# Two layers of GLA, forgetting, differential and block attention with RMS norms

A Trainium2 kernel in Tile, and a series of changes to it. Each change is traced through the code, then its result is given.

The kernel runs a fixed plan of weight steps: each step loads a slab into `raw`, splits it into F32R `hi` and `lo` parts, and multiplies it with the split activations into PSUM. Finished blocks go to `done` callbacks that evacuate PSUM and append generator tasks, and `tick` advances those tasks between weight steps. Tasks share work tiles through the `Slots` free lists and wait for each other through keys in `ready`. The `gla` task builds gate decays from a small projection, forms scores at seven block levels within each 128-row half, and adds a cross-half term through `px` and `sx`. Row scales come from `first_rms` for layer 0 and `row_stats` for layer 1, and semaphores derived from tile accesses order the engines.

## The inputs

The reference program's inputs, by name, type and shape:

~~~text
x: float32 [1, 256, 2048]
norm_g: float32 [2, 2048]
w_in: float32 [2, 2048, 7700]
fox_fb: float32 [2, 4]
diff_lam: float32 [2, 4, 64]
diff_norm_g: float32 [2, 128]
gla_wa2: float32 [2, 16, 256]
gla_ba: float32 [2, 256]
gla_norm_g: float32 [2, 128]
w_out: float32 [2, 2048, 2048]
final_norm_g: float32 [2048]
~~~

## The kernel

This version passes the check below. Parts that the changes do not touch are left out, as marked.

~~~python
import math
from collections import deque
from contextlib import ExitStack
from functools import partial
import ml_dtypes
import numpy as np
import concourse.bass as bass
import concourse.tile as tile
from concourse import mybir
from concourse._compat import with_exitstack
F32 = mybir.dt.float32
F32R = mybir.dt.float32r
BF16 = mybir.dt.bfloat16
U8 = mybir.dt.uint8
AF = mybir.ActivationFunctionType
OP = mybir.AluOpType
AX = mybir.AxisListType
P = 128
SEQ = 256
D = 2048
DEPTH = 2
KT = D // P
H = 4
HD = 128
GW = 512
EPS = 1e-6
GLA_LEVELS = (64, 32, 16, 8, 4, 2, 1)
NL = len(GLA_LEVELS)
GLA_TAU = 16.0
NEG = -1.0e30
RAW_BUFS = 4
PART_BUFS = 4
WARM = 8
HALVED = 3
X_AT = (24, 28, 32, 36)
T4 = 10
T2 = 6
LANDS = 4
STEP_W = 1024
PART_W = 1088
DIFF_HALF = 8
MOBA_HALF = 16
SEGMENTS = (
# ... lines 44 to 48 left out
COL = {}
# ... lines 50 to 53 left out
D_IN = _off
TYPES = {"f": np.float32, "b": ml_dtypes.bfloat16}
# ... lines 56 to 58 left out
    def put(name, a, kind="f"):
        parts = tables[kind]
        at[name] = (sum(x.shape[1] for x in parts), a.shape[1])
        parts.append(np.ascontiguousarray(a, TYPES[kind]))
# ... lines 63 to 79 left out
CONST, CAT = _constants()
def _blocks():
    def whole(name):
        return [(COL[name], 512)]
    def block(w, l, cols, kind="rows", groups=(0, 1, 2, 3)):
        kts = [g * 4 + i for g in groups for i in range(4)]
        n = sum(z for _, z in cols)
        return {"w": w, "l": l, "cols": cols, "n": n, "kind": kind, "kts": kts, "per": 4 if n * 4 <= STEP_W else 2}
# ... lines 88 to 107 left out
_BLOCKS = _blocks()
LAYER = 20
FIRST = tuple(l * LAYER + i for l in range(DEPTH) for i in range(3))
# ... lines 111 to 125 left out
def in_steps(w_in, w_out):
    w, flat = {"w_in": w_in, "w_out": w_out}, []
    for s in _steps():
        b = _BLOCKS[s["block"]]
        for_kt = [np.concatenate([w[b["w"]][b["l"], k * P:(k + 1) * P, c:c + n] for c, n in b["cols"]], 1) for k in s["kts"]]
        flat.append(np.stack(for_kt, 1).reshape(-1))
    return np.concatenate(flat)
def bcast_rows(ap1d, offset, n):
    return bass.AP(tensor=ap1d.tensor, offset=ap1d.offset + offset, ap=[[0, P], [1, n]])
class Costed:
    def __init__(self, eng, fixed, per):
        self.eng, self.fixed, self.per, self.us = eng, fixed, per, 0.0
    def __getattr__(self, name):
        f = getattr(self.eng, name)
        def call(*args, **kw):
            n = max(int(np.prod(a.shape[1:])) for a in args if hasattr(a, "shape"))
            self.us += self.fixed + self.per * n
            return f(*args, **kw)
        return call
class Slots:
    def __init__(self, pool, name, n, **kw):
        self.pool, self.name, self.kw = pool, name, kw
        self.free = deque(range(n))
        self.held = {}
    def get(self, shape, dt=F32):
        i = self.free.popleft()
        t = self.pool.tile(shape, dt, name=f"{self.name}{i}", tag=f"{self.name}{i}", bufs=1)
        self.held[id(t)] = (i, t)
        return t
    def take(self, shape, dt=F32):
        while not self.free:
            yield
        return self.get(shape, dt)
    def put(self, *tiles):
        for t in tiles:
            self.free.append(self.held.pop(id(t))[0])
# ... lines 162 to 179 left out
):
    nc = tc.nc
    v_ = Costed(nc.vector, 0.06, 1.05e-3)
    a_ = Costed(nc.scalar, 0.22, 0.88e-3)
    g_, t_ = nc.gpsimd, nc.tensor
    cp = ctx.enter_context(tc.tile_pool(name="cp", bufs=1))
    big = ctx.enter_context(tc.tile_pool(name="big", bufs=1))
    wst = ctx.enter_context(tc.tile_pool(name="wst", bufs=1))
    wk = ctx.enter_context(tc.tile_pool(name="wk", bufs=1))
    sm = ctx.enter_context(tc.tile_pool(name="sm", bufs=4))
    mm = ctx.enter_context(tc.tile_pool(name="mm", bufs=2, space=bass.MemoryType.PSUM))
    sd = ctx.enter_context(tc.tile_pool(name="sd", bufs=1, space=bass.MemoryType.PSUM))
    dr = ctx.enter_context(tc.tile_pool(name="dr", bufs=1, space=bass.MemoryType.DRAM))
    ctx.enter_context(tc.manual_schedule())
    s4 = Slots(wk, "four", T4)
    s2 = Slots(wk, "two", T2)
    s8 = Slots(wk, "eight", 1)
    sgs = Slots(wk, "gate", 2)
    side = Slots(sd, "side", 2)
    far = Slots(dr, "far", 6)
    def take_side():
        return (yield from side.take([P, 1024]))
    tasks = []
    ready = set()
    env = {}
    left = {"v": 0.0, "a": 0.0, "pe": 0.0}
    def tick(limited=True):
        moved = False
        for t in list(tasks):
            if limited and (v_.us > left["v"] or a_.us > left["a"]):
                break
            moved = True
            try:
                next(t)
            except StopIteration:
                tasks.remove(t)
        return moved
    def until(key):
        while key not in ready:
            yield
    def matmul(out, lhsT, rhs, start, stop, tiles=1):
        left["pe"] += int(np.prod(rhs.shape[1:])) * (4 if lhsT.dtype == F32 else 1) / 2400.0 / tiles
        t_.matmul(out, lhsT, rhs, start=start, stop=stop)
    def transpose(out, src):
        left["pe"] += 0.109
        t_.transpose(out, src, ident)
    def spawn(task):
        box = []
        def run():
            box.append((yield from task))
        tasks.append(run())
        return box
    def joined(box):
        while not box:
            yield
        return box[0]
    def turned(pool, srcs, drop):
        x = sum(z.shape[2] for z in srcs)
        t = yield from pool.take([P, x * P])
        to, at = t.rearrange("p (j x r) -> p j x r", j=4, r=32), 0
        for z in srcs:
            v_.transpose(to[:, :, at:at + z.shape[2]], z)
            at += z.shape[2]
        drop()
        yield
# ... lines 245 to 247 left out
        yield
        g_.dma_start(t, d.rearrange("j c i f -> (j c) (i f)"))
        far.put(d)
        for _ in range(LANDS):
            yield
        return t, t.rearrange("p (i x r) -> p x i r", i=4, r=32)
    def squares(rows):
        return [rows.rearrange("p m (h j c) -> p j (m h) c", j=4, c=32)]
    def in_squares(t):
        return t.rearrange("p x (i r) -> p x i r", r=32)
    def put_in_order(pool, t, v, scale=1.0):
        z = yield from s4.take([P, v.shape[1], P])
        a_.activation(in_squares(z), v, AF.Copy, scale=scale)
        pool.put(t)
        return z
    ct = cp.tile([P, CONST["f"].shape[1]], F32, name="ct")
    ngt = cp.tile([P, DEPTH, KT], F32, name="ngt")
    xs = big.tile([P, 2, D], F32, name="xs")
    def cst(name):
        o, n = CAT[name]
        return ct[:, o:o + n]
    ident = cst("ident")
    since = [cst("after"), cst("upto")]
    heads = cst("heads")
    masks = cp.tile([P, NL, 64], U8, name="masks")
    fb = cp.tile([P, DEPTH, H], F32, name="fb")
    dng = cp.tile([P, DEPTH], F32, name="dng")
    gng = cp.tile([P, DEPTH], F32, name="gng")
    wa = cp.tile([17, DEPTH, 256], F32, name="wa")
    ones_r = cp.tile([P, P], F32R, name="ones_r")
    neg_b = cp.tile([P, P], BF16, name="neg_b")
    neg4 = neg_b[:, None, :].to_broadcast([P, H, P])
    halfpow = cp.tile([P, 8], F32, name="halfpow")
    at17 = cp.tile([17, SEQ], F32, name="at17")
    lam = cp.tile([P, DEPTH], F32, name="lam")
    ls2 = cp.tile([P, DEPTH, 2], F32, name="ls2")
    tq = cp.tile([P, 2, NL, 2, 64], F32, name="tq")
    one = cp.tile([P, 1], F32, name="one")
    zeros = s4.get([P, 512], BF16)
    nc.vector.memset(zeros, 0.0)
    nc.vector.memset(halfpow, -0.5)
    nc.vector.memset(one, 1.0)
    def keep_warm(n):
        warm = side.get([P, 1024])
        for _ in range(n):
            t_.matmul(warm[:, :512], zeros[:, :P], zeros, start=True, stop=True)
        side.put(warm)
    keep_warm(WARM)
    nc.scalar.activation(halfpow, halfpow, AF.Copy)
    nc.vector.memset(at17, 1.0)
    def constants():
        yield from until(("h", 0, 3))
        nc.scalar.dma_start(wa[0:16], gla_wa2.rearrange("l r e -> r l e"))
        nc.scalar.dma_start(wa[16:17].rearrange("p l e -> p (l e)"), gla_ba.rearrange("(o l) e -> o (l e)", o=1))
        yield
        c, n = CAT["masks"]
        mb = s4.get([P, n], BF16)
        nc.scalar.dma_start(mb, const_b[:, c:c + n])
        yield
        c, n = CAT["neg"]
        nc.scalar.dma_start(neg_b, const_b[:, c:c + n])
        nc.scalar.dma_start(gng, gla_norm_gt)
        nc.scalar.dma_start(fb.rearrange("p l h -> p (l h)"), bcast_rows(fox_fb, 0, DEPTH * H))
        yield
        lamt = s2.get([P, DEPTH, 4, 64])
        nc.scalar.dma_start(lamt.rearrange("p l a d -> p (l a d)"), bcast_rows(diff_lam, 0, DEPTH * 256))
        nc.scalar.dma_start(dng, diff_norm_gt)
        yield
        v_.tensor_copy(masks.rearrange("p l t -> p (l t)"), mb)
        v_.tensor_scalar(ones_r, ident, 0.0, 1.0, op0=OP.mult, op1=OP.add)
        s4.put(mb)
        ready.add("constants")
        yield
        lp = s2.get([P, DEPTH, 2, 64])
        for l in range(DEPTH):
            v_.tensor_mul(lp[:, l], lamt[:, l, 0:4:2], lamt[:, l, 1:4:2])
            v_.tensor_reduce(ls2[:, l], lp[:, l], axis=AX.X, op=OP.add)
        s2.put(lp, lamt)
        yield
        a_.activation(ls2, ls2, AF.Exp)
        yield
        for l in range(DEPTH):
            li = 0.8 - 0.6 * math.exp(-0.3 * l)
            v_.scalar_tensor_tensor(lam[:, l:l + 1], ls2[:, l, 0:1], li, ls2[:, l, 1:2], op0=OP.add, op1=OP.subtract)
            v_.tensor_scalar(dng[:, l:l + 1], dng[:, l:l + 1], 1.0 - li, None, op0=OP.mult)
    hTp = big.tile([P, KT, 2, SEQ], F32R, name="hTp")
    hT = [hTp[:, :, 0], hTp[:, :, 1]]
    mT = [big.tile([P, KT, SEQ], F32R, name="mTh"), big.tile([P, KT, SEQ], F32R, name="mTl")]
    def before_pow(ss, n, inv):
        t = sm.tile([P, 8], F32, name="pw")
        v_.tensor_scalar(t[:, :n], ss, inv, EPS, op0=OP.mult, op1=OP.add)
        return t[:, :n]
    def power(dst, t, n):
        g_.tensor_tensor(dst, t, halfpow[:, :n], op=OP.pow)
    def hi_of(hi, src, scale=1.0):
        a_.activation(hi, src, AF.Copy, scale=scale)
    def lo_of(lo, src, hi):
        v_.tensor_sub(lo, src, hi.bitcast(F32))
    def square_sum(parts, m, c, i):
        junk = s2.get([P, 512])
        n = c.stop - c.start
        a_.activation(junk[:, :n], xs[:, m, c], AF.Square, accum_out=parts[:, m, i:i + 1])
        s2.put(junk)
    def split_x(z, l, chunk):
        t = yield from s4.take([P, 4, SEQ])
        for k in range(4):
            a_.activation(t[:, k].rearrange("p (m i r) -> p m i r", m=2, r=32), z[:, k::4], AF.Copy,
                          scale=ngt[:, l, chunk * 4 + k:chunk * 4 + k + 1])
        yield
        hi, lo = (h[:, chunk * 4:chunk * 4 + 4] for h in hT)
        hi_of(hi, t)
        yield
        lo_of(lo, t, hi)
        s4.put(t)
        ready.add(("h", l, chunk))
    def make_hT(l, chunk, parts):
        yield
        c = slice(chunk * 512, chunk * 512 + 512)
        rows = [xs[:, m, c].rearrange("p (k j c) -> p j k c", j=4, c=32) for m in range(2)]
        box = spawn(turned(s4, rows, lambda: None))
        yield
        for m in range(2):
            square_sum(parts, m, c, chunk)
        ready.add(("sq", l, chunk))
        t, z = yield from joined(box)
        yield from split_x(z, l, chunk)
        s4.put(t)
    def row_stats(l, parts):
        for c in range(4):
            yield from until(("sq", l, c))
        yield
        ss = sm.tile([P, 2], F32, name="ssum", bufs=2)
        v_.tensor_reduce(ss, parts[:, :, 0:4], axis=AX.X, op=OP.add)
        t = before_pow(ss, 2, 1.0 / D)
        r = sm.tile([P, 2], F32, name="rstd", bufs=2)
        power(r, t, 2)
        env["r", l] = r
        ready.add(("r", l))
    def rows_of(l, ps, dst, func=AF.Copy):
        r = env["r", l]
        for m in range(2):
            a_.activation(dst[:, m], ps[m], func, scale=r[:, m:m + 1])
    def split_group(l, gi, t):
        hi, lo = (z[:, gi * 4:gi * 4 + 4].rearrange("p h (m t) -> p m h t", m=2) for z in mT)
        src = t.rearrange("p (m h) t -> p m h t", m=2)
        hi_of(hi, src)
        yield
        lo_of(lo, src, hi)
        s4.put(t)
        ready.add(("m", l, gi))
    def gated_rows(o, ops, rs, sg):
        mixed = yield from s4.take([P, 2, GW])
        for m in range(2):
            for h in range(H):
                a_.activation(mixed[:, m, h * P:(h + 1) * P], o[:, m, h], AF.Copy, scale=rs[:, m, h:h + 1])
            yield
        side.put(ops)
        v_.tensor_mul(mixed, mixed, sg)
        sgs.put(sg)
        yield
        return mixed
    def finish_rows(l, gi, o, ops, scale, sg, g):
# ... lines 410 to 412 left out
        ss = sm.tile([P, 2, H], F32, name="ssh")
# ... lines 414 to 419 left out
        rs = sm.tile([P, 2, H], F32, name="rsh")
# ... lines 421 to 426 left out
        t, v = yield from turned(s4, squares(mixed), lambda: s4.put(mixed))
        z = yield from put_in_order(s4, t, v, g)
        yield
        yield from split_group(l, gi, z)
    def log_sigmoid(dst, xin, e):
        a_.activation(e, xin, AF.Abs)
        a_.activation(e, e, AF.Exp, scale=-1.0)
        a_.activation(e, e, AF.Ln, bias=1.0)
        yield
        v_.scalar_tensor_tensor(dst, xin, 0.0, e, op0=OP.min, op1=OP.subtract)
    def gla_first(l, ps):
        r = env["r", l]
        an = sm.tile([P, 2, 16], F32, name="an", bufs=2)
        sg = sgs.get([P, 2, GW])
        env["gla_sg", l] = sg
        for m in range(2):
            a_.activation(an[:, m], ps[m][:, 0:16], AF.Copy, scale=r[:, m:m + 1])
            a_.activation(sg[:, m, :332], ps[m][:, 16:], AF.Silu, scale=r[:, m:m + 1])
        tasks.append(gla(l, an))
    def gla_qk(l, ps):
        t = s4.get([P, 2, GW])
        rows_of(l, ps, t)
        tasks.append(gla_turn(l, t))
    def gla_turn(l, t):
        yield
        own = yield from s2.take([P, 2, H, 64])
        q, k = (t[:, :, i * 256:(i + 1) * 256].rearrange("p m (h d) -> p m h d", h=H) for i in range(2))
        for m in range(2):
            v_.tensor_mul(own[:, m], q[:, m], k[:, m])
        dgs = sm.tile([P, 2, H], F32, name="dgs", bufs=2)
        v_.tensor_reduce(dgs, own, axis=AX.X, op=OP.add)
        s2.put(own)
        env["dgs", l] = dgs
        yield
# ... lines 461 to 463 left out
    def gla_gate(l, ps):
        r, sg = env["r", l], env["gla_sg", l]
        vn = s4.get([P, 2, GW])
        fx = sm.tile([P, 2, H], F32, name="fx", bufs=2)
        for m in range(2):
            a_.activation(fx[:, m], ps[m][:, 180:184], AF.Copy, scale=r[:, m:m + 1])
            a_.activation(sg[:, m, 332:], ps[m][:, :180], AF.Silu, scale=r[:, m:m + 1])
            a_.activation(vn[:, m, :164], ps[m][:, 184:], AF.Copy, scale=r[:, m:m + 1])
        env["fox_v", l] = vn
        env["forget", l] = Forget()
        tasks.append(fox_forget(l, fx, env["forget", l]))
    def gla_v(l, ps):
        r8 = sm.tile([P, 2], F32, name="r8", bufs=2)
        v_.tensor_scalar(r8, env["r", l], 0.125, None, op0=OP.mult)
        vn = s4.get([P, 2, GW])
        for m in range(2):
            a_.activation(vn[:, m], ps[m], AF.Copy, scale=r8[:, m:m + 1])
        env["gla_v", l] = vn
        ready.add(("gla_v", l))
    def gla(l, an):
        yield from until("constants")
        ps = yield from take_side()
        for m in range(2):
            transpose(ps[0:16, m * P:(m + 1) * P], an[:, m])
        yield
        v_.tensor_copy(at17[0:16], ps[0:16, 0:256])
        side.put(ps)
        yield
        al = yield from take_side()
        for pair in range(2):
            matmul(al[:, pair * SEQ:(pair + 1) * SEQ], wa[:, l, pair * P:(pair + 1) * P], at17, True, True)
        yield
        e = yield from s2.take([P, 512])
        gl = yield from s2.take([P, 2, SEQ])
        yield from log_sigmoid(gl.rearrange("p a t -> p (a t)"), al[:, :512], e)
        s2.put(e)
        side.put(al)
        yield
        F = yield from s2.take([P, 2, 2, P])
        for pair in range(2):
            for m in range(2):
                v_.tensor_tensor_scan(F[:, pair, m], one.to_broadcast([P, P]), gl[:, pair, m * P:(m + 1) * P], 0.0,
                                      op0=OP.mult, op1=OP.add)
        s2.put(gl)
        yield from until(("gla_qk", l))
        qkT = env["gla_qk", l]
        dgs = env["dgs", l].rearrange("p m h -> p (m h)")
        sT = yield from s4.take([P, 2, H, P])
        for c in range(8):
            a_.activation(sT[:, c // 4, c % 4], ident, AF.Copy, scale=dgs[:, c:c + 1])
        sx = yield from s2.take([P, H, P])
        for pair in range(2):
            ee = yield from s8.take([P, 2, NL + 1, P])
            for i, h in enumerate(GLA_LEVELS):
                f = F[:, pair].rearrange("p m (b two h) -> p m b two h", two=2, h=h)
                z = ee[:, :, i].rearrange("p m (b two h) -> p m b two h", two=2, h=h)
                mid = f[:, :, :, 0, h - 1:h].to_broadcast([P, 2, 64 // h, h])
                v_.tensor_sub(z[:, :, :, 0], mid, f[:, :, :, 0])
                v_.tensor_sub(z[:, :, :, 1], f[:, :, :, 1], mid)
                if i % 3 == 2:
                    yield
            v_.tensor_sub(ee[:, 0, NL], F[:, pair, 0, P - 1:].to_broadcast([P, P]), F[:, pair, 0])
            yield
            a_.activation(ee[:, 0], ee[:, 0], AF.Exp, scale=1.0 / GLA_TAU)
            a_.activation(ee[:, 1, :NL], ee[:, 1, :NL], AF.Exp, scale=1.0 / GLA_TAU)
            a_.activation(ee[:, 1, NL], F[:, pair, 1], AF.Exp, scale=1.0 / GLA_TAU)
            yield
            def half(z, h, second):
                return z.rearrange("p m (b two h) -> p m b two h", two=2, h=h)[:, :, :, second]
            qv, kv = (qkT.rearrange("p (m c) t -> p c m t", m=2)[:, c] for c in (pair, 2 + pair))
            for i, h in enumerate(GLA_LEVELS):
                for hh in range(2):
                    rows = slice(hh * 64, hh * 64 + 64)
                    v_.tensor_mul(tq[rows, :, i, hh].rearrange("p m (b h) -> p m b h", h=h), half(ee[rows, :, i], h, 1),
                                  half(qv[rows], h, 1))
                if i == 3:
                    yield
            yield
            for i, h in enumerate(GLA_LEVELS):
                dst = half(ee[:, :, i], h, 0)
                v_.tensor_mul(dst, dst, half(kv, h, 0))
            yield
            v_.tensor_mul(ee[:, 0, NL], ee[:, 0, NL], kv[:, 0])
            v_.tensor_mul(ee[:, 1, NL], ee[:, 1, NL], qv[:, 1])
            yield
            for m in range(2):
                pcs = yield from take_side()
                pc = pcs.rearrange("p (l x c) -> p l x c", l=NL + 1, x=2)
                for i in range(NL):
                    matmul(pc[:, i], ee[:, m, i], tq[:, m, i], True, True)
                yield
                for i, h in enumerate(GLA_LEVELS):
                    if h >= 32:
                        for k in range(0, P, 2 * h):
                            a_.activation(sT[k:k + h, m, pair * 2:pair * 2 + 2, k + h:k + 2 * h],
                                          pc[k:k + h, i, :, k // 2:k // 2 + h], AF.Copy)
                        continue
                    dst = sT[:, m, pair * 2:pair * 2 + 2].rearrange("p x (b two h) -> p x b two h", two=2, h=h)[:, :, :, 1]
                    src = pc[:, i].rearrange("p x (b h) -> p x b h", h=h)
                    mk = masks[:, i].rearrange("p (b h) -> p b h", h=h)[:, None].to_broadcast([P, 2, 64 // h, h])
                    v_.copy_predicated(dst, mk, src)
                side.put(pcs)
            px = yield from take_side()
            for hh in range(2):
                rows = slice(hh * 64, hh * 64 + 64)
                matmul(px[:, hh * 512:hh * 512 + P], ee[rows, 0, NL], ee[rows, 1, NL], True, True, tiles=2)
            s8.put(ee)
            yield
            a_.activation(sx[:, pair * 2:pair * 2 + 2], px.rearrange("p (h t) -> p h t", h=2)[:, :, :P], AF.Copy)
            side.put(px)
        s4.put(qkT)
        s2.put(F)
        yield from until(("gla_v", l))
        yield
        vn = env["gla_v", l]
        ops = yield from take_side()
        o = ops.rearrange("p (m h d) -> p m h d", m=2, h=H)
        for h in range(H):
            matmul(o[:, 0, h], sT[:, 0, h], vn[:, 0, h * P:(h + 1) * P], True, True)
        for h in range(H):
            matmul(o[:, 1, h], sT[:, 1, h], vn[:, 1, h * P:(h + 1) * P], True, False)
            matmul(o[:, 1, h], sx[:, h], vn[:, 0, h * P:(h + 1) * P], False, True)
        s4.put(sT, vn)
        s2.put(sx)
        yield
        yield from finish_rows(l, 3, o, ops, None, env["gla_sg", l], gng[:, l:l + 1])
    def softmax_part(m, qT, kT, rows, scale, su, forget=None):
        ps = yield from take_side()
        S = ps.rearrange("p (j h s) -> p j h s", j=2, h=H)
        for kt in range(m + 1):
# ... lines 594 to 596 left out
            for h in range(H):
                matmul(dst[:, h], qT[rows, m * H + h], kT[1][rows, kt * H + h],
                       forget is None, forget is None or h == H - 1)
        yield
        v_.tensor_add(S[:, m], S[:, m], neg4)
        mx = sm.tile([P, H], F32, name="mx")
# ... lines 603 to 606 left out
        nb = sm.tile([P, H], F32, name="nb")
        v_.tensor_scalar(nb, mx, -scale, None, op0=OP.mult)
        yield
        if m == 0:
            p = yield from s2.take([P, H, P])
        else:
            p = yield from s4.take([P, H, 2, P])
# ... lines 614 to 620 left out
    def turned_p(p, m, drop):
        if m == 0:
            return turned(s2, [p.rearrange("p h (j c) -> p j h c", c=32)], drop)
        return turned(s4, [p.rearrange("p h a (j c) -> p j (h a) c", c=32)], drop)
    def attend(l, gi, name, qT, kT, forget=None):
        su = sm.tile([P, 2, H], F32, name="su")
        rs = sm.tile([P, 2, H], F32, name="rs")
        boxes = []
        for m, pool in enumerate((s2, s4)):
            p = yield from softmax_part(m, qT, kT, slice(0, P), HD ** -0.5, su, forget)
            if m:
                s4.put(qT, kT[0])
# ... lines 633 to 635 left out
            for h in range(H):
                a_.activation(p[:, h], p[:, h], AF.Copy, scale=rs[:, m, h:h + 1])
            yield
            boxes.append(spawn(turned_p(p, m, partial(pool.put, p))))
# ... lines 640 to 648 left out
        for h in range(H):
            v0, v1 = (vn[:, j, h * P:(h + 1) * P] for j in range(2))
            matmul(o[:, 0, h], v0, p0[:, h], True, True)
            matmul(o[:, 1, h], v0, p1[:, 2 * h], True, False)
            matmul(o[:, 1, h], v1, p1[:, 2 * h + 1], False, True)
        s2.put(t0)
        s4.put(t1, vn)
        yield
# ... lines 657 to 662 left out
    def rows_product(pt, vn):
        ops = yield from take_side()
        o = ops.rearrange("p (m h d) -> p m h d", m=2, h=H)
        for h in range(H):
            matmul(o[:, 0, h], pt[0][:, h], vn[:, 0, h * P:(h + 1) * P], True, True)
        for h in range(H):
            matmul(o[:, 1, h], pt[1][:, h], vn[:, 0, h * P:(h + 1) * P], True, False)
            matmul(o[:, 1, h], pt[2][:, h], vn[:, 1, h * P:(h + 1) * P], False, True)
        return o, ops
    class Forget:
        def __init__(self):
            self.fg = []
        def __call__(self, dst, kt):
            matmul(dst, ones_r, self.fg[0][:, kt], True, False)
            matmul(dst, ones_r, self.fg[1][:, kt], False, False)
        def release(self):
            s4.put(*self.fg)
    def fox_v(l, ps):
        r, vn = env["r", l], env["fox_v", l]
        for m in range(2):
            a_.activation(vn[:, m, 164:], ps[m], AF.Copy, scale=r[:, m:m + 1])
        ready.add(("fox_v", l))
    def fox_forget(l, fx, forget):
        yield
        v_.tensor_add(fx, fx, fb[:, l, None, :].to_broadcast([P, 2, H]))
        e = sm.tile([P, 2, H], F32, name="fe", bufs=2)
        f = sm.tile([P, 2, H], F32, name="f", bufs=2)
# ... lines 690 to 692 left out
        fh = sm.tile([P, 2, H], F32R, name="fh", bufs=2)
        fl = sm.tile([P, 2, H], F32R, name="fl", bufs=2)
# ... lines 695 to 706 left out
    def fox(l):
        yield from until(("fox_q", l))
        yield from until(("fox_k", l))
        yield from until(("forget", l))
        yield
        yield from attend(l, 0, "fox", env["fox_q", l], env["fox_k", l], env["forget", l])
# ... lines 713 to 729 left out
        def turn(l, t):
            yield
            if half:
                yield from rotate(t)
            z, v = yield from turned(s4, squares(t), lambda: s4.put(t))
            if name.endswith("_q"):
                env[name, l] = yield from put_in_order(s4, z, v)
            else:
                env[name, l] = z, v
            ready.add((name, l))
        def done(l, ps):
            t = s4.get([P, 2, GW])
            rows_of(l, ps, t)
            tasks.append(turn(l, t))
            if then:
                tasks.append(then(l))
        return done
    def gate_rows(name, turn):
        def turns(l, sg):
            yield
            env[name, l] = yield from turned(s4, squares(sg), lambda: sgs.put(sg))
            ready.add((name, l))
        def done(l, ps):
            sg = sgs.get([P, 2, GW])
            rows_of(l, ps, sg, AF.Silu)
            if turn:
                tasks.append(turns(l, sg))
                return
            env[name, l] = sg
            ready.add((name, l))
        return done
    def rows_v(name):
        def done(l, ps):
            vn = s4.get([P, 2, GW])
            rows_of(l, ps, vn)
            env[name, l] = vn
            ready.add((name, l))
        return done
    def diff(l):
# ... lines 769 to 773 left out
        su = [sm.tile([P, 2, H], F32, name="su") for _ in range(2)]
        def product(dst, i, h, m, kt):
            rows = slice(i * 64, i * 64 + 64)
            matmul(dst, qT[rows, m * H + h], kT[1][rows, kt * H + h], True, True, tiles=2)
        def least(S, n, axis):
            mx = sm.tile([P, n], F32, name=f"mx{n}")
            v_.tensor_reduce(mx, S, axis=axis, op=OP.max)
            nb = sm.tile([P, n], F32, name=f"nb{n}")
            v_.tensor_scalar(nb, mx, -scale, None, op0=OP.mult)
            return nb
        ps = yield from take_side()
        S = ps.rearrange("p (i h s) -> p i h s", i=2, h=H)
# ... lines 786 to 805 left out
        T = [z.rearrange("p (j h s) -> p j h s", j=2, h=H) for z in pair]
# ... lines 807 to 827 left out
        rs = [sm.tile([P, 2, H], F32, name="rs") for _ in range(2)]
        for i in range(2):
            v_.reciprocal(rs[i], su[i])
        c = sm.tile([P, 2, H], F32, name="nr")
# ... lines 832 to 854 left out
    def moba(l):
        yield from until(("moba_q", l))
        yield from until(("moba_k", l))
        yield
        yield from attend(l, 2, "moba", env["moba_q", l], env["moba_k", l])
    fng = {}
    def residual(chunk):
        def done(l, ps):
            c = slice(chunk * 512, chunk * 512 + ps[0].shape[1])
            for m in range(2):
                v_.tensor_add(xs[:, m, c], ps[m], xs[:, m, c])
            if chunk == 0:
                env["parts", l + 1] = sm.tile([P, 2, 5], F32, name="parts", bufs=2)
                if l + 1 < DEPTH:
                    tasks.append(row_stats(l + 1, env["parts", l + 1]))
            if l + 1 < DEPTH:
                tasks.append(make_hT(l + 1, chunk, env["parts", l + 1]))
            else:
                tasks.append(final_part(chunk, c))
        return done
    def final_part(chunk, c):
# ... lines 876 to 886 left out
        if chunk == 3:
            yield
            base = sm.tile([P, 2], F32, name="base", bufs=1)
# ... lines 890 to 892 left out
    def final_rows(m, ps):
        parts = env["parts", DEPTH]
        c = slice(D - 256, D)
        v_.tensor_add(xs[:, m, c], ps, xs[:, m, c])
        square_sum(parts, m, c, 4)
        t = sm.tile([P, 1], F32, name="tf", bufs=2)
        v_.tensor_scalar(t, parts[:, m, 4:5], 1.0 / D, env["base"][:, m:m + 1], op0=OP.mult, op1=OP.add)
        v_.tensor_mul(xs[:, m, c], xs[:, m, c], fng[3][:, 256:])
        r = sm.tile([P, 1], F32, name="rf", bufs=2)
        power(r, t, 1)
        rows = out[0, m * P:(m + 1) * P, :]
        a_.activation(xs[:, m, 1280:], xs[:, m, 1280:], AF.Copy, scale=r)
        nc.scalar.dma_start(rows[:, 1280:], xs[:, m, 1280:])
        for i in range(2):
            q = slice(i * 640, (i + 1) * 640)
            v_.tensor_scalar(xs[:, m, q], xs[:, m, q], r, None, op0=OP.mult)
            nc.sync.dma_start(rows[:, q], xs[:, m, q])
    dones = []
    for l in range(DEPTH):
        dones += [(l, f) for f in (
            gla_first, gla_qk, gla_gate, gla_v, by_rows("fox_q"), by_rows("fox_k", fox), fox_v, gate_rows("fox_g", True),
            by_rows("diff_q", None, "rope_d", DIFF_HALF, 64), by_rows("diff_k", diff, "rope_d", DIFF_HALF, 64),
            gate_rows("diff_g", False),
            by_rows("moba_q", None, "rope_m", MOBA_HALF, HD), by_rows("moba_k", moba, "rope_m", MOBA_HALF, HD),
            rows_v("diff_v"), gate_rows("moba_g", True), rows_v("moba_v"),
            residual(0), residual(1), residual(2), residual(3),
        )]
    dones.append((DEPTH - 1, None))
    blocks = []
    for i, (z, (l, f)) in enumerate(zip(_BLOCKS, dones)):
# ... lines 923 to 926 left out
    for z in _steps():
        b = blocks[z["block"]]
        plan.append({**z, "block": b, "need": {(b["need"], b["l"], k // 4) for k in z["kts"]}})
    xts = []
    def load_x(a, b):
        if a % 4 == 0:
            xts.append(s4.get([P, 4, SEQ]))
        nc.sync.dma_start(xts[a // 4][:, a % 4:(b - 1) % 4 + 1], xt[:, a:b])
    def load(i):
        s = plan[i]
        if i == 0:
            g_.dma_start(ngt, norm_gt)
            load_x(0, 2)
        if i < 24 and i % 6 == 0 and i:
            load_x(i // 6 * 4, i // 6 * 4 + 4)
        per, n = s["block"]["per"], s["block"]["n"]
        raw = wst.tile([P, STEP_W], F32, name="raw", bufs=RAW_BUFS)
        raw = raw[:, :per * n]
        s["raw"] = raw.rearrange("p (j c) -> p j c", j=per)
        src = weights[s["at"]:s["at"] + P * per * n].rearrange("(p c) -> p c", p=P)
        if i < HALVED:
            (nc.sync if i else nc.scalar).dma_start(raw[:, :n], src[:, :n])
# ... lines 949 to 953 left out
    def xt_hi(kt):
        src, g = xts[kt // 4][:, kt % 4], ngt[:, 0, kt:kt + 1]
        if kt < 2:
            v_.tensor_scalar(hT[0][:, kt], src, g, None, op0=OP.mult)
        else:
            hi_of(hT[0][:, kt], src, g)
    def xt_lo(kt):
        v_.scalar_tensor_tensor(hT[1][:, kt], xts[kt // 4][:, kt % 4], ngt[:, 0, kt:kt + 1], hT[0][:, kt].bitcast(F32),
                                op0=OP.mult, op1=OP.subtract)
    def split_xt(kts):
        for kt in kts:
            xt_hi(kt)
        for kt in kts:
            xt_lo(kt)
        if kts[-1] % 4 == 3:
            ready.add(("h", 0, kts[-1] // 4))
    def first_rms():
        def fold(t):
            for n in (2, 1):
                v_.tensor_add(t[:, 0:n], t[:, 0:n], t[:, n:2 * n])
        for c in range(4):
            yield from until(("h", 0, c))
            a_.activation(xts[c], xts[c], AF.Square)
            if c in (1, 2):
                v_.tensor_add(xts[0], xts[0], xts[c])
                s4.put(xts[c])
            if c > 1:
                fold(xts[0 if c == 2 else 3])
        yield
        yield
        ps = side.get([P, 1024])
        for m in range(2):
            for c in (0, 3):
                matmul(ps[:, m:m + 1], xts[c][:, 0, m * P:(m + 1) * P], one, c == 0, c == 3)
        t = before_pow(ps[:, 0:2], 2, 1.0 / D)
        side.put(ps)
        s4.put(xts[0], xts[3])
        r = sm.tile([P, 2], F32, name="rstd", bufs=2)
        power(r, t, 2)
        env["r", 0] = r
        ready.add(("r", 0))
    def parts_of(s):
        per, n = s["block"]["per"], s["block"]["n"]
        for name in ("hi", "lo"):
            if s["block"]["kind"] == "apart":
                s[name] = s4.get([P, per, n], F32R)
                continue
            t = wst.tile([P, PART_W], F32R, name=name, bufs=PART_BUFS)
            s[name] = t[:, :per * n].rearrange("p (j c) -> p j c", j=per)
        if s is plan[0]:
            split_xt(s["kts"])
        for j in (slice(0, 1), slice(1, 2)) if any(s is z for z in plan[:HALVED]) else (slice(0, per),):
            hi_of(s["hi"][:, j], s["raw"][:, j])
            lo_of(s["lo"][:, j], s["raw"][:, j], s["hi"][:, j])
    def multiply(s):
        b = s["block"]
        n, (lh, ll) = b["n"], b["lhs"]
        if s["first"]:
            b["ps"] = side.get([P, 1024]) if b["aside"] else mm.tile([P, 1024], F32, name="mm")
        ps = b["ps"]
        if b["kind"] == "apart":
            b.setdefault("steps", []).append(s)
            if s["last"]:
                b["ps1"] = side.get([P, 1024])
            for m, o, steps in ((0, ps[:, :n], [s]), (1, b.get("ps1"), b["steps"])):
                if m == 1 and not s["last"]:
                    break
                for z in steps:
                    for j, kt in enumerate(z["kts"]):
                        first, last = z["first"] and j == 0, z["last"] and j == len(z["kts"]) - 1
                        hi, lo, ts = z["hi"][:, j], z["lo"][:, j], slice(m * P, (m + 1) * P)
                        matmul(o[:, :n], lh[:, kt, ts], hi, first, False)
                        matmul(o[:, :n], lh[:, kt, ts], lo, False, False)
# ... lines 1027 to 1033 left out
        for x, part, j, kt in products:
                for m in range(2):
                    matmul(ps[:, m * 512:m * 512 + n], x[:, kt, m * P:(m + 1) * P], s[part][:, j],
                           s["first"] and j == 0 and x is lh and part == "hi", part == "lo" and (True, j) == end)
    def results(b):
        ps, n = b["ps"], b["n"]
        return ps[:, 0:n], ps[:, 512:512 + n]
    def give_time():
        for k, e in (("v", v_), ("a", a_)):
            left[k] = min(left[k] + left["pe"], e.us + 3.0)
        left["pe"] = 0.0
    ahead = PART_BUFS - 1
    def prepare(i):
        if i == 3:
            split_xt((2, 3))
        if 5 < i < 24 and i % 6 < 2:
            split_xt([i // 6 * 4 + i % 6 * 2 + k for k in range(2)])
        if i < len(plan):
            parts_of(plan[i])
        if i + RAW_BUFS < len(plan):
            load(i + RAW_BUFS)
    def settle(waiting, force):
        while waiting:
            if waiting[0]["key"] not in ready or not s4.free or not sgs.free:
                if not force:
                    return
                tick(False)
                continue
            b = waiting.popleft()
            b["done"](results(b))
            if b["aside"]:
                side.put(b["ps"])
    for i in range(RAW_BUFS):
        load(i)
    for i in range(ahead):
        prepare(i)
    nc.scalar.dma_start(ct, const)
    s4.put(zeros)
    g_.memset(tq, 0.0)
    tasks += [constants()]
    rms = first_rms()
    waiting = deque()
    for i, s in enumerate(plan):
        if ("r", 0) not in ready:
            next(rms, None)
        prepare(i + ahead)
        if i in X_AT:
            c = slice(X_AT.index(i) * 512, X_AT.index(i) * 512 + 512)
            nc.sync.dma_start(xs[:, :, c], x[0, :, c].rearrange("(m p) c -> p m c", p=P))
        settle(waiting, s["first"] and len(waiting) > 1)
        while not s["need"] <= ready:
            tick(False)
# ... lines 1086 to 1089 left out
        tick()
    while tasks:
        tick(False)
    b = plan[-1]["block"]
    final_rows(0, b["ps"][:, :256])
    final_rows(1, b["ps1"][:, :256])
_INS = ["x", "xt", "norm_gt", "weights", "fox_fb", "diff_lam", "diff_norm_gt", "gla_wa2", "gla_ba", "gla_norm_gt",
        "final_norm_g", "const", "const_b"]
def kernel(**inputs):
# ... lines 1099 to 1101 left out
    g = given.pop("norm_g")
    given["norm_gt"] = np.ascontiguousarray(g.reshape(DEPTH, KT, P).transpose(2, 0, 1))
    for name in ("diff_norm_g", "gla_norm_g"):
        given[name + "t"] = np.ascontiguousarray(given.pop(name).T)
    given["xt"] = np.ascontiguousarray(given["x"][0].T.reshape(KT, P, SEQ).transpose(1, 0, 2))
    given["weights"] = in_steps(given.pop("w_in"), given.pop("w_out"))
    given["const"], given["const_b"] = CONST["f"], CONST["b"]
    nc = bacc.Bacc("TRN2", target_bir_lowering=False, num_devices=1, dynamic_dma_scratch_size=4096)
    arrays, args = {}, []
    for name in _INS:
        a = given[name]
        arrays[f"in_{name}"] = a
        args.append(nc.dram_tensor(f"in_{name}", a.shape, mybir.dt.from_np(a.dtype), kind="ExternalInput").ap())
    args.append(nc.dram_tensor("out_0", (1, SEQ, D), F32, kind="ExternalOutput").ap())
# ... lines 1116 to 1120 left out
~~~

## The check

Each version is built for the chip and then run in the instruction-level simulator with its race detector on. The run must end, and the outputs must be finite and agree with the reference within bounds. A version can fail by a data race (a PSUM bank conflict among them), a semaphore race, a deadlock, NaN or inf, wrong values, a read of memory that it has not written, or a refusal by the build. The simulator fills memory that was never written with NaN and refuses most reads of bytes that still belong to an earlier tile. Tile gives a tile its slot at its first write; tiles of one tag take their slots in the order in which the code first writes them, while other ready work may be reordered; a deadlock over slots is found when the kernel is built.

## Change 1, to the kernel above

~~~diff
--- before.py
+++ after.py
@@ -273,12 +273,14 @@
     fb = cp.tile([P, DEPTH, H], F32, name="fb")
     dng = cp.tile([P, DEPTH], F32, name="dng")
     gng = cp.tile([P, DEPTH], F32, name="gng")
-    wa = cp.tile([17, DEPTH, 256], F32, name="wa")
+    wa = cp.tile([P, DEPTH, 256], F32R, name="wa")
     ones_r = cp.tile([P, P], F32R, name="ones_r")
     neg_b = cp.tile([P, P], BF16, name="neg_b")
     neg4 = neg_b[:, None, :].to_broadcast([P, H, P])
     halfpow = cp.tile([P, 8], F32, name="halfpow")
-    at17 = cp.tile([17, SEQ], F32, name="at17")
+    at = cp.tile([P, SEQ], F32R, name="at")
+    an = cp.tile([P, 2, 4, 32], F32, name="an")
+    qx = cp.tile([P, 2, P], F32, name="qx")
     lam = cp.tile([P, DEPTH], F32, name="lam")
     ls2 = cp.tile([P, DEPTH, 2], F32, name="ls2")
     tq = cp.tile([P, 2, NL, 2, 64], F32, name="tq")
@@ -294,11 +296,13 @@
         side.put(warm)
     keep_warm(WARM)
     nc.scalar.activation(halfpow, halfpow, AF.Copy)
-    nc.vector.memset(at17, 1.0)
     def constants():
         yield from until(("h", 0, 3))
-        nc.scalar.dma_start(wa[0:16], gla_wa2.rearrange("l r e -> r l e"))
-        nc.scalar.dma_start(wa[16:17].rearrange("p l e -> p (l e)"), gla_ba.rearrange("(o l) e -> o (l e)", o=1))
+        w3 = s2.get([P, DEPTH, 256])
+        g_.memset(w3, 0.0)
+        for i in range(0, 96, 32):
+            nc.scalar.dma_start(w3[i:i + 16], gla_wa2.rearrange("l r e -> r l e"))
+            nc.scalar.dma_start(w3[i + 16:i + 17].rearrange("p l e -> p (l e)"), gla_ba.rearrange("(o l) e -> o (l e)", o=1))
         yield
         c, n = CAT["masks"]
         mb = s4.get([P, n], BF16)
@@ -316,6 +320,10 @@
         v_.tensor_copy(masks.rearrange("p l t -> p (l t)"), mb)
         v_.tensor_scalar(ones_r, ident, 0.0, 1.0, op0=OP.mult, op1=OP.add)
         s4.put(mb)
+        hi_of(wa, w3)
+        yield
+        lo_of(wa[64:96], w3[64:96], wa[64:96])
+        s2.put(w3)
         ready.add("constants")
         yield
         lp = s2.get([P, DEPTH, 2, 64])
@@ -436,13 +444,12 @@
         v_.scalar_tensor_tensor(dst, xin, 0.0, e, op0=OP.min, op1=OP.subtract)
     def gla_first(l, ps):
         r = env["r", l]
-        an = sm.tile([P, 2, 16], F32, name="an", bufs=2)
         sg = sgs.get([P, 2, GW])
         env["gla_sg", l] = sg
         for m in range(2):
-            a_.activation(an[:, m], ps[m][:, 0:16], AF.Copy, scale=r[:, m:m + 1])
+            a_.activation(an[:, m, 0:3, 0:16], ps[m][:, None, 0:16].to_broadcast([P, 3, 16]), AF.Copy, scale=r[:, m:m + 1])
             a_.activation(sg[:, m, :332], ps[m][:, 16:], AF.Silu, scale=r[:, m:m + 1])
-        tasks.append(gla(l, an))
+        tasks.append(gla(l))
     def gla_qk(l, ps):
         t = s4.get([P, 2, GW])
         rows_of(l, ps, t)
@@ -480,18 +487,19 @@
             a_.activation(vn[:, m], ps[m], AF.Copy, scale=r8[:, m:m + 1])
         env["gla_v", l] = vn
         ready.add(("gla_v", l))
-    def gla(l, an):
+    def gla(l):
         yield from until("constants")
         ps = yield from take_side()
         for m in range(2):
-            transpose(ps[0:16, m * P:(m + 1) * P], an[:, m])
-        yield
-        v_.tensor_copy(at17[0:16], ps[0:16, 0:256])
+            transpose(ps[:, m * P:(m + 1) * P], an[:, m].rearrange("p a r -> p (a r)"))
+        yield
+        v_.tensor_copy(at, ps[:, :SEQ])
+        lo_of(at[32:64], ps[32:64, :SEQ], at[32:64])
         side.put(ps)
         yield
         al = yield from take_side()
         for pair in range(2):
-            matmul(al[:, pair * SEQ:(pair + 1) * SEQ], wa[:, l, pair * P:(pair + 1) * P], at17, True, True)
+            matmul(al[:, pair * SEQ:(pair + 1) * SEQ], wa[:, l, pair * P:(pair + 1) * P], at, True, True)
         yield
         e = yield from s2.take([P, 512])
         gl = yield from s2.take([P, 2, SEQ])
@@ -544,7 +552,9 @@
                 v_.tensor_mul(dst, dst, half(kv, h, 0))
             yield
             v_.tensor_mul(ee[:, 0, NL], ee[:, 0, NL], kv[:, 0])
-            v_.tensor_mul(ee[:, 1, NL], ee[:, 1, NL], qv[:, 1])
+            for hh in range(2):
+                rows = slice(hh * 64, hh * 64 + 64)
+                v_.tensor_mul(qx[rows, hh], ee[rows, 1, NL], qv[rows, 1])
             yield
             for m in range(2):
                 pcs = yield from take_side()
@@ -564,12 +574,10 @@
                     v_.copy_predicated(dst, mk, src)
                 side.put(pcs)
             px = yield from take_side()
-            for hh in range(2):
-                rows = slice(hh * 64, hh * 64 + 64)
-                matmul(px[:, hh * 512:hh * 512 + P], ee[rows, 0, NL], ee[rows, 1, NL], True, True, tiles=2)
+            matmul(px[:, :2 * P], ee[:, 0, NL], qx.rearrange("p h t -> p (h t)"), True, True)
             s8.put(ee)
             yield
-            a_.activation(sx[:, pair * 2:pair * 2 + 2], px.rearrange("p (h t) -> p h t", h=2)[:, :, :P], AF.Copy)
+            a_.activation(sx[:, pair * 2:pair * 2 + 2], px[:, :2 * P].rearrange("p (h t) -> p h t", h=2), AF.Copy)
             side.put(px)
         s4.put(qkT)
         s2.put(F)
@@ -979,6 +987,7 @@
                 s4.put(xts[c])
             if c > 1:
                 fold(xts[0 if c == 2 else 3])
+        v_.tensor_add(xts[0][:, 0], xts[0][:, 0], xts[3][:, 0])
         yield
         yield
         ps = side.get([P, 1024])
~~~

The change turns the gate projection of `gla` into one 128-row F32R product of hi and lo parts, merges the two `px` matmuls through `qx`, and adds `xts[3]` into `xts[0]` in `first_rms`. Two things are to be checked: whether every element of `an` and `qx` that the PE reads has been written, and whether the `first_rms` matmuls count each chunk's squares exactly once.

`an` has 4 × 32 = 128 columns for each `m`. The line that fills it, `a_.activation(an[:, m, 0:3, 0:16], ...)`, covers 48 of them. Columns 16 to 31 of three blocks and all of block 3, 80 columns, keep the simulator's NaN. A PE transpose computes `in.T @ identity` (the Trainium skill, "TensorE: Matmul & The Clock Gate"), so each column of `an` becomes one partition of the side tile `ps`. 80 of its 128 partitions are NaN over all 256 columns when `v_.tensor_copy(at, ps[:, :SEQ])` reads them. `qx` has a hole too: `qx[rows, hh]` covers one half of it, but its matmul comes later in the same task.

After the loop in `first_rms`, `xts[0][:, 0]` sums 12 slices and `xts[3][:, 0]` sums 4. The new `v_.tensor_add` brings the first to 16, and `for c in (0, 3)` still adds `xts[3]`, so four slices count twice. That spoils `r` earlier, but with finite numbers, so the NaN in `ps` is what stops the version. On a chip, column 16 would carry leftover bytes as the bias factor.

Verdict: it produces NaN or inf.

Result: the version produced NaN or inf.

~~~text
NonfiniteError: side0_638 has 20480 nan elements, 62.5%
~~~

## Change 2, to the kernel above

~~~diff
--- before.py
+++ after.py
@@ -273,12 +273,14 @@
     fb = cp.tile([P, DEPTH, H], F32, name="fb")
     dng = cp.tile([P, DEPTH], F32, name="dng")
     gng = cp.tile([P, DEPTH], F32, name="gng")
-    wa = cp.tile([17, DEPTH, 256], F32, name="wa")
+    wa = cp.tile([P, DEPTH, 256], F32R, name="wa")
     ones_r = cp.tile([P, P], F32R, name="ones_r")
     neg_b = cp.tile([P, P], BF16, name="neg_b")
     neg4 = neg_b[:, None, :].to_broadcast([P, H, P])
     halfpow = cp.tile([P, 8], F32, name="halfpow")
-    at17 = cp.tile([17, SEQ], F32, name="at17")
+    at = cp.tile([P, SEQ], F32R, name="at")
+    an = cp.tile([P, 2, 4, 32], F32, name="an")
+    qx = cp.tile([P, 2, P], F32, name="qx")
     lam = cp.tile([P, DEPTH], F32, name="lam")
     ls2 = cp.tile([P, DEPTH, 2], F32, name="ls2")
     tq = cp.tile([P, 2, NL, 2, 64], F32, name="tq")
@@ -294,11 +296,13 @@
         side.put(warm)
     keep_warm(WARM)
     nc.scalar.activation(halfpow, halfpow, AF.Copy)
-    nc.vector.memset(at17, 1.0)
     def constants():
         yield from until(("h", 0, 3))
-        nc.scalar.dma_start(wa[0:16], gla_wa2.rearrange("l r e -> r l e"))
-        nc.scalar.dma_start(wa[16:17].rearrange("p l e -> p (l e)"), gla_ba.rearrange("(o l) e -> o (l e)", o=1))
+        w3 = s2.get([P, DEPTH, 256])
+        g_.memset(w3, 0.0)
+        for i in range(0, 96, 32):
+            nc.scalar.dma_start(w3[i:i + 16], gla_wa2.rearrange("l r e -> r l e"))
+            nc.scalar.dma_start(w3[i + 16:i + 17].rearrange("p l e -> p (l e)"), gla_ba.rearrange("(o l) e -> o (l e)", o=1))
         yield
         c, n = CAT["masks"]
         mb = s4.get([P, n], BF16)
@@ -316,6 +320,10 @@
         v_.tensor_copy(masks.rearrange("p l t -> p (l t)"), mb)
         v_.tensor_scalar(ones_r, ident, 0.0, 1.0, op0=OP.mult, op1=OP.add)
         s4.put(mb)
+        hi_of(wa, w3)
+        yield
+        lo_of(wa[64:96], w3[64:96], wa[64:96])
+        s2.put(w3)
         ready.add("constants")
         yield
         lp = s2.get([P, DEPTH, 2, 64])
@@ -436,13 +444,12 @@
         v_.scalar_tensor_tensor(dst, xin, 0.0, e, op0=OP.min, op1=OP.subtract)
     def gla_first(l, ps):
         r = env["r", l]
-        an = sm.tile([P, 2, 16], F32, name="an", bufs=2)
         sg = sgs.get([P, 2, GW])
         env["gla_sg", l] = sg
         for m in range(2):
-            a_.activation(an[:, m], ps[m][:, 0:16], AF.Copy, scale=r[:, m:m + 1])
+            a_.activation(an[:, m, 0:3, 0:16], ps[m][:, None, 0:16].to_broadcast([P, 3, 16]), AF.Copy, scale=r[:, m:m + 1])
             a_.activation(sg[:, m, :332], ps[m][:, 16:], AF.Silu, scale=r[:, m:m + 1])
-        tasks.append(gla(l, an))
+        tasks.append(gla(l))
     def gla_qk(l, ps):
         t = s4.get([P, 2, GW])
         rows_of(l, ps, t)
@@ -480,18 +487,19 @@
             a_.activation(vn[:, m], ps[m], AF.Copy, scale=r8[:, m:m + 1])
         env["gla_v", l] = vn
         ready.add(("gla_v", l))
-    def gla(l, an):
+    def gla(l):
         yield from until("constants")
         ps = yield from take_side()
         for m in range(2):
-            transpose(ps[0:16, m * P:(m + 1) * P], an[:, m])
-        yield
-        v_.tensor_copy(at17[0:16], ps[0:16, 0:256])
+            transpose(ps[:, m * P:(m + 1) * P], an[:, m].rearrange("p a r -> p (a r)"))
+        yield
+        v_.tensor_copy(at, ps[:, :SEQ])
+        lo_of(at[32:64], ps[32:64, :SEQ], at[32:64])
         side.put(ps)
         yield
         al = yield from take_side()
         for pair in range(2):
-            matmul(al[:, pair * SEQ:(pair + 1) * SEQ], wa[:, l, pair * P:(pair + 1) * P], at17, True, True)
+            matmul(al[:, pair * SEQ:(pair + 1) * SEQ], wa[:, l, pair * P:(pair + 1) * P], at, True, True)
         yield
         e = yield from s2.take([P, 512])
         gl = yield from s2.take([P, 2, SEQ])
@@ -544,7 +552,9 @@
                 v_.tensor_mul(dst, dst, half(kv, h, 0))
             yield
             v_.tensor_mul(ee[:, 0, NL], ee[:, 0, NL], kv[:, 0])
-            v_.tensor_mul(ee[:, 1, NL], ee[:, 1, NL], qv[:, 1])
+            for hh in range(2):
+                rows = slice(hh * 64, hh * 64 + 64)
+                v_.tensor_mul(qx[rows, hh], ee[rows, 1, NL], qv[rows, 1])
             yield
             for m in range(2):
                 pcs = yield from take_side()
@@ -983,8 +993,7 @@
         yield
         ps = side.get([P, 1024])
         for m in range(2):
-            for c in (0, 3):
-                matmul(ps[:, m:m + 1], xts[c][:, 0, m * P:(m + 1) * P], one, c == 0, c == 3)
+            matmul(ps[:, m:m + 1], xts[0][:, 0, m * P:(m + 1) * P], one, True, True)
         t = before_pow(ps[:, 0:2], 2, 1.0 / D)
         side.put(ps)
         s4.put(xts[0], xts[3])
@@ -1070,6 +1079,9 @@
     nc.scalar.dma_start(ct, const)
     s4.put(zeros)
     g_.memset(tq, 0.0)
+    g_.memset(qx, 0.0)
+    g_.memset(an, 0.0)
+    g_.memset(an[:, :, 0:3, 16:17], 1.0)
     tasks += [constants()]
     rms = first_rms()
     waiting = deque()
~~~

The change rebuilds the gate projection of `gla` as one F32R product over 128 rows, writes the decayed queries to a zeroed `qx`, and has `first_rms` multiply `xts[0]` alone. Two things are to be checked: whether the `px` matmuls read operands that hold the query product, and whether `xts[0]` holds the squares of all four chunks when `first_rms` sums it.

`a_.activation(ee[:, 1, NL], F[:, pair, 1], AF.Exp, scale=1.0 / GLA_TAU)` leaves only decays in `ee[:, 1, NL]`. The new loop puts decay times query into `qx[rows, hh]` and does not touch `ee`. The `px` matmuls still name `ee[rows, 0, NL], ee[rows, 1, NL]`, so they multiply decayed keys by bare decays. `sx` copies that, and `matmul(o[:, 1, h], sx[:, h], vn[:, 0, h * P:(h + 1) * P], False, True)` adds it to rows 128 to 255, for both pairs and both layers, without any query in it.

In `first_rms`, chunks 1 and 2 are added to `xts[0]`, and `fold` reduces it to 12 slices in `xts[0][:, 0]`. Chunk 3 is squared and folded in `xts[3]`, 4 slices. The new matmul reads `xts[0]` alone, yet `before_pow` scales by `1.0 / D`: 1536 columns are summed and divided by 2048, so layer 0's `r` is too large.

The `r` fault acts first, since `gla_first` already scales by it. Every byte read has been written and all numbers stay finite, so both faults reach the output as wrong values.

Verdict: it gives wrong values.

Result: the version gave wrong values.

~~~text
output 0 (1, 256, 2048): relative error 3.730e-01 (under 2e-2 is asked for); farthest at (0, 130, 1656): -15.674286842346191 for 23.262855529785156
~~~

## Change 3, to the kernel above

~~~diff
--- before.py
+++ after.py
@@ -273,12 +273,14 @@
     fb = cp.tile([P, DEPTH, H], F32, name="fb")
     dng = cp.tile([P, DEPTH], F32, name="dng")
     gng = cp.tile([P, DEPTH], F32, name="gng")
-    wa = cp.tile([17, DEPTH, 256], F32, name="wa")
+    wa = cp.tile([P, DEPTH, 256], F32R, name="wa")
     ones_r = cp.tile([P, P], F32R, name="ones_r")
     neg_b = cp.tile([P, P], BF16, name="neg_b")
     neg4 = neg_b[:, None, :].to_broadcast([P, H, P])
     halfpow = cp.tile([P, 8], F32, name="halfpow")
-    at17 = cp.tile([17, SEQ], F32, name="at17")
+    at = cp.tile([P, SEQ], F32R, name="at")
+    an = cp.tile([P, 2, 4, 32], F32, name="an")
+    qx = cp.tile([P, 2, P], F32, name="qx")
     lam = cp.tile([P, DEPTH], F32, name="lam")
     ls2 = cp.tile([P, DEPTH, 2], F32, name="ls2")
     tq = cp.tile([P, 2, NL, 2, 64], F32, name="tq")
@@ -294,11 +296,13 @@
         side.put(warm)
     keep_warm(WARM)
     nc.scalar.activation(halfpow, halfpow, AF.Copy)
-    nc.vector.memset(at17, 1.0)
     def constants():
         yield from until(("h", 0, 3))
-        nc.scalar.dma_start(wa[0:16], gla_wa2.rearrange("l r e -> r l e"))
-        nc.scalar.dma_start(wa[16:17].rearrange("p l e -> p (l e)"), gla_ba.rearrange("(o l) e -> o (l e)", o=1))
+        w3 = s2.get([P, DEPTH, 256])
+        g_.memset(w3, 0.0)
+        for i in range(0, 96, 32):
+            nc.scalar.dma_start(w3[i:i + 16], gla_wa2.rearrange("l r e -> r l e"))
+            nc.scalar.dma_start(w3[i + 16:i + 17].rearrange("p l e -> p (l e)"), gla_ba.rearrange("(o l) e -> o (l e)", o=1))
         yield
         c, n = CAT["masks"]
         mb = s4.get([P, n], BF16)
@@ -316,6 +320,10 @@
         v_.tensor_copy(masks.rearrange("p l t -> p (l t)"), mb)
         v_.tensor_scalar(ones_r, ident, 0.0, 1.0, op0=OP.mult, op1=OP.add)
         s4.put(mb)
+        hi_of(wa, w3)
+        yield
+        lo_of(wa[64:96], w3[64:96], wa[64:96])
+        s2.put(w3)
         ready.add("constants")
         yield
         lp = s2.get([P, DEPTH, 2, 64])
@@ -436,13 +444,12 @@
         v_.scalar_tensor_tensor(dst, xin, 0.0, e, op0=OP.min, op1=OP.subtract)
     def gla_first(l, ps):
         r = env["r", l]
-        an = sm.tile([P, 2, 16], F32, name="an", bufs=2)
         sg = sgs.get([P, 2, GW])
         env["gla_sg", l] = sg
         for m in range(2):
-            a_.activation(an[:, m], ps[m][:, 0:16], AF.Copy, scale=r[:, m:m + 1])
+            a_.activation(an[:, m, 0:3, 0:16], ps[m][:, None, 0:16].to_broadcast([P, 3, 16]), AF.Copy, scale=r[:, m:m + 1])
             a_.activation(sg[:, m, :332], ps[m][:, 16:], AF.Silu, scale=r[:, m:m + 1])
-        tasks.append(gla(l, an))
+        tasks.append(gla(l))
     def gla_qk(l, ps):
         t = s4.get([P, 2, GW])
         rows_of(l, ps, t)
@@ -480,18 +487,19 @@
             a_.activation(vn[:, m], ps[m], AF.Copy, scale=r8[:, m:m + 1])
         env["gla_v", l] = vn
         ready.add(("gla_v", l))
-    def gla(l, an):
+    def gla(l):
         yield from until("constants")
         ps = yield from take_side()
         for m in range(2):
-            transpose(ps[0:16, m * P:(m + 1) * P], an[:, m])
-        yield
-        v_.tensor_copy(at17[0:16], ps[0:16, 0:256])
+            transpose(ps[:, m * P:(m + 1) * P], an[:, m].rearrange("p a r -> p (a r)"))
+        yield
+        v_.tensor_copy(at, ps[:, :SEQ])
+        lo_of(at[32:64], ps[32:64, :SEQ], at[32:64])
         side.put(ps)
         yield
         al = yield from take_side()
         for pair in range(2):
-            matmul(al[:, pair * SEQ:(pair + 1) * SEQ], wa[:, l, pair * P:(pair + 1) * P], at17, True, True)
+            matmul(al[:, pair * SEQ:(pair + 1) * SEQ], wa[:, l, pair * P:(pair + 1) * P], at, True, True)
         yield
         e = yield from s2.take([P, 512])
         gl = yield from s2.take([P, 2, SEQ])
@@ -544,7 +552,9 @@
                 v_.tensor_mul(dst, dst, half(kv, h, 0))
             yield
             v_.tensor_mul(ee[:, 0, NL], ee[:, 0, NL], kv[:, 0])
-            v_.tensor_mul(ee[:, 1, NL], ee[:, 1, NL], qv[:, 1])
+            for hh in range(2):
+                rows = slice(hh * 64, hh * 64 + 64)
+                v_.tensor_mul(qx[rows, hh], ee[rows, 1, NL], qv[rows, 1])
             yield
             for m in range(2):
                 pcs = yield from take_side()
@@ -564,12 +574,10 @@
                     v_.copy_predicated(dst, mk, src)
                 side.put(pcs)
             px = yield from take_side()
-            for hh in range(2):
-                rows = slice(hh * 64, hh * 64 + 64)
-                matmul(px[:, hh * 512:hh * 512 + P], ee[rows, 0, NL], ee[rows, 1, NL], True, True, tiles=2)
+            matmul(px[:, :2 * P], ee[:, 0, NL], qx.rearrange("p h t -> p (h t)"), True, True)
             s8.put(ee)
             yield
-            a_.activation(sx[:, pair * 2:pair * 2 + 2], px.rearrange("p (h t) -> p h t", h=2)[:, :, :P], AF.Copy)
+            a_.activation(sx[:, pair * 2:pair * 2 + 2], px[:, :2 * P].rearrange("p (h t) -> p h t", h=2), AF.Copy)
             side.put(px)
         s4.put(qkT)
         s2.put(F)
~~~

The change makes the gate projection of `gla` one 128-row F32R product fed by a persistent `an`, and replaces the two half-height `px` matmuls with one over `qx`. Two things are to be checked: whether all columns of `an` that the transposes read hold defined values, including the bias ones, and whether the blocks of `qx` outside each head's rows are zero at the `px` matmul.

`an` is a `cp` tile of 128 columns for each `m`, and `gla_first` fills `an[:, m, 0:3, 0:16]`: 3 × 16 = 48 columns. The bias columns, index 16 of each block, are among the 80 left as never-written memory, which the simulator holds as NaN. The transpose now takes all 128 columns and computes `in.T @ identity` (the Trainium skill, "TensorE: Matmul & The Clock Gate"), so column c lands on partition c of the side tile `ps`. 80 partitions of `ps` are then NaN across 256 columns, and `v_.tensor_copy(at, ps[:, :SEQ])` reads them. The zero rows of `wa` do not mask this, because zero times NaN is NaN.

`qx` is written as `qx[0:64, 0]` and `qx[64:128, 1]`. The single `px` matmul contracts over 128 rows, so it also reads `qx[64:128, 0]` and `qx[0:64, 1]`, which are never-written as well. This second fault lies inside the pair loop of `gla`, after the transposes, so `ps` is met first.

A chip would be harmed too: leftover bytes in column 16 would scale `gla_ba`.

Verdict: it produces NaN or inf.

Result: the version produced NaN or inf.

~~~text
NonfiniteError: side0_637 has 20480 nan elements, 62.5%
~~~

## Change 4, to the kernel above

~~~diff
--- before.py
+++ after.py
@@ -273,12 +273,14 @@
     fb = cp.tile([P, DEPTH, H], F32, name="fb")
     dng = cp.tile([P, DEPTH], F32, name="dng")
     gng = cp.tile([P, DEPTH], F32, name="gng")
-    wa = cp.tile([17, DEPTH, 256], F32, name="wa")
+    wa = cp.tile([P, DEPTH, 256], F32R, name="wa")
     ones_r = cp.tile([P, P], F32R, name="ones_r")
     neg_b = cp.tile([P, P], BF16, name="neg_b")
     neg4 = neg_b[:, None, :].to_broadcast([P, H, P])
     halfpow = cp.tile([P, 8], F32, name="halfpow")
-    at17 = cp.tile([17, SEQ], F32, name="at17")
+    at = cp.tile([P, SEQ], F32R, name="at")
+    an = cp.tile([P, 2, 4, 32], F32, name="an")
+    qx = cp.tile([P, 2, P], F32, name="qx")
     lam = cp.tile([P, DEPTH], F32, name="lam")
     ls2 = cp.tile([P, DEPTH, 2], F32, name="ls2")
     tq = cp.tile([P, 2, NL, 2, 64], F32, name="tq")
@@ -294,11 +296,13 @@
         side.put(warm)
     keep_warm(WARM)
     nc.scalar.activation(halfpow, halfpow, AF.Copy)
-    nc.vector.memset(at17, 1.0)
     def constants():
         yield from until(("h", 0, 3))
-        nc.scalar.dma_start(wa[0:16], gla_wa2.rearrange("l r e -> r l e"))
-        nc.scalar.dma_start(wa[16:17].rearrange("p l e -> p (l e)"), gla_ba.rearrange("(o l) e -> o (l e)", o=1))
+        w3 = s2.get([P, DEPTH, 256])
+        g_.memset(w3, 0.0)
+        for i in range(0, 96, 32):
+            nc.scalar.dma_start(w3[i:i + 16], gla_wa2.rearrange("l r e -> r l e"))
+            nc.scalar.dma_start(w3[i + 16:i + 17].rearrange("p l e -> p (l e)"), gla_ba.rearrange("(o l) e -> o (l e)", o=1))
         yield
         c, n = CAT["masks"]
         mb = s4.get([P, n], BF16)
@@ -316,6 +320,10 @@
         v_.tensor_copy(masks.rearrange("p l t -> p (l t)"), mb)
         v_.tensor_scalar(ones_r, ident, 0.0, 1.0, op0=OP.mult, op1=OP.add)
         s4.put(mb)
+        hi_of(wa, w3)
+        yield
+        lo_of(wa[64:96], w3[64:96], wa[64:96])
+        s2.put(w3)
         ready.add("constants")
         yield
         lp = s2.get([P, DEPTH, 2, 64])
@@ -436,13 +444,12 @@
         v_.scalar_tensor_tensor(dst, xin, 0.0, e, op0=OP.min, op1=OP.subtract)
     def gla_first(l, ps):
         r = env["r", l]
-        an = sm.tile([P, 2, 16], F32, name="an", bufs=2)
         sg = sgs.get([P, 2, GW])
         env["gla_sg", l] = sg
         for m in range(2):
-            a_.activation(an[:, m], ps[m][:, 0:16], AF.Copy, scale=r[:, m:m + 1])
+            a_.activation(an[:, m, 0:3, 0:16], ps[m][:, None, 0:16].to_broadcast([P, 3, 16]), AF.Copy, scale=r[:, m:m + 1])
             a_.activation(sg[:, m, :332], ps[m][:, 16:], AF.Silu, scale=r[:, m:m + 1])
-        tasks.append(gla(l, an))
+        tasks.append(gla(l))
     def gla_qk(l, ps):
         t = s4.get([P, 2, GW])
         rows_of(l, ps, t)
@@ -480,18 +487,19 @@
             a_.activation(vn[:, m], ps[m], AF.Copy, scale=r8[:, m:m + 1])
         env["gla_v", l] = vn
         ready.add(("gla_v", l))
-    def gla(l, an):
+    def gla(l):
         yield from until("constants")
         ps = yield from take_side()
         for m in range(2):
-            transpose(ps[0:16, m * P:(m + 1) * P], an[:, m])
-        yield
-        v_.tensor_copy(at17[0:16], ps[0:16, 0:256])
+            transpose(ps[:, m * P:(m + 1) * P], an[:, m].rearrange("p a r -> p (a r)"))
+        yield
+        v_.tensor_copy(at, ps[:, :SEQ])
+        lo_of(at[32:64], ps[32:64, :SEQ], at[32:64])
         side.put(ps)
         yield
         al = yield from take_side()
         for pair in range(2):
-            matmul(al[:, pair * SEQ:(pair + 1) * SEQ], wa[:, l, pair * P:(pair + 1) * P], at17, True, True)
+            matmul(al[:, pair * SEQ:(pair + 1) * SEQ], wa[:, l, pair * P:(pair + 1) * P], at, True, True)
         yield
         e = yield from s2.take([P, 512])
         gl = yield from s2.take([P, 2, SEQ])
@@ -544,7 +552,9 @@
                 v_.tensor_mul(dst, dst, half(kv, h, 0))
             yield
             v_.tensor_mul(ee[:, 0, NL], ee[:, 0, NL], kv[:, 0])
-            v_.tensor_mul(ee[:, 1, NL], ee[:, 1, NL], qv[:, 1])
+            for hh in range(2):
+                rows = slice(hh * 64, hh * 64 + 64)
+                v_.tensor_mul(qx[rows, hh], ee[rows, 1, NL], qv[rows, 1])
             yield
             for m in range(2):
                 pcs = yield from take_side()
@@ -564,12 +574,10 @@
                     v_.copy_predicated(dst, mk, src)
                 side.put(pcs)
             px = yield from take_side()
-            for hh in range(2):
-                rows = slice(hh * 64, hh * 64 + 64)
-                matmul(px[:, hh * 512:hh * 512 + P], ee[rows, 0, NL], ee[rows, 1, NL], True, True, tiles=2)
+            matmul(px[:, :2 * P], ee[:, 0, NL], qx.rearrange("p h t -> p (h t)"), True, True)
             s8.put(ee)
             yield
-            a_.activation(sx[:, pair * 2:pair * 2 + 2], px.rearrange("p (h t) -> p h t", h=2)[:, :, :P], AF.Copy)
+            a_.activation(sx[:, pair * 2:pair * 2 + 2], px[:, :2 * P].rearrange("p (h t) -> p h t", h=2), AF.Copy)
             side.put(px)
         s4.put(qkT)
         s2.put(F)
@@ -979,12 +987,12 @@
                 s4.put(xts[c])
             if c > 1:
                 fold(xts[0 if c == 2 else 3])
+        v_.tensor_add(xts[0][:, 0], xts[0][:, 0], xts[3][:, 0])
         yield
         yield
         ps = side.get([P, 1024])
         for m in range(2):
-            for c in (0, 3):
-                matmul(ps[:, m:m + 1], xts[c][:, 0, m * P:(m + 1) * P], one, c == 0, c == 3)
+            matmul(ps[:, m:m + 1], xts[0][:, 0, m * P:(m + 1) * P], one, True, True)
         t = before_pow(ps[:, 0:2], 2, 1.0 / D)
         side.put(ps)
         s4.put(xts[0], xts[3])
@@ -1070,6 +1078,9 @@
     nc.scalar.dma_start(ct, const)
     s4.put(zeros)
     g_.memset(tq, 0.0)
+    g_.memset(qx, 0.0)
+    g_.memset(an, 0.0)
+    g_.memset(an[:, :, 0:3, 16:17], 1.0)
     tasks += [constants()]
     rms = first_rms()
     waiting = deque()
~~~

The change makes the gate projection of `gla` one 128-row F32R product, forms `px` with one matmul over a zeroed `qx`, and folds `xts[3]` into `xts[0]` before `first_rms` multiplies. Two things are to be checked: whether the row blocks of `at` and `wa` pair into hi and lo products with the bias counted once, and whether `qx` keeps its off-head blocks zero across pairs and layers.

`w3` is zeroed, then gets `gla_wa2` on rows i to i+15 and `gla_ba` on row i+16 for i = 0, 32, 64. `hi_of(wa, w3)` rounds all rows and `lo_of` turns rows 64 to 95 into remainders, before `ready.add("constants")`, for which `gla` waits. `at` is rounded everywhere, and rows 32 to 63 become remainders. The blocks therefore give hi·hi, lo·hi, hi·lo and zero. Column 16 of three blocks of `an` is 1.0, whose remainder is 0, so the bias enters as hi + 0 + lo. `gla_first` rewrites columns 0 to 15 only.

`g_.memset(qx, 0.0)` covers 128 × 256. Every pair and layer writes `qx[0:64, 0]` and `qx[64:128, 1]`; the other two blocks stay zero, so each 128-column half of `px` sums one head's 64 rows. `sx` reads the same `px[:, :2 * P]`.

In `first_rms`, 12 slices plus 4 make 16 in `xts[0][:, 0]`. Each `m` has one matmul into its own column; the second one's start clears bits, not data (the Trainium skill, "PSUM — Partial Sum Buffer").

Verdict: it passes the check.

Result: the version passed the check.
